# A change to a kernel

A Trainium2 kernel in raw Bass. Each change is traced through the code before it is run; then its result is given, and at the end why.

## The inputs

From the reference program:

~~~python
D_MODEL = 1024
BATCH = 1
SEQ = 256
DEPTH = 1
CHUNK = 64
D_SSM = D_MODEL // 2
SSM_GROUP = 16
N_GROUPS = D_SSM // SSM_GROUP
STATE = 64
N_HEADS = 8
HEAD_DIM = 64
D_ATTN = N_HEADS * HEAD_DIM
D_IN = D_SSM + 3 * D_ATTN
D_FF = 4 * D_MODEL
Q_BLOCK = 128
EPS = 1e-6
DT_MIN = 1e-3
DT_MAX = 1e-1
DEPTH_2 = 2
CONF_WIDTH = 512
CONF_KERNEL = 31
SC_WIDTH = 512
SC_KERNEL = 3
MLA_HEADS = 8
QK_NOPE = 64
QK_ROPE = 32
V_HEAD = 64
Q_LORA = 384
KV_LORA = 256
MLA_WIDTH = MLA_HEADS * V_HEAD
ROPE_THETA = 10000.0
N_BRANCH = 3
LN_EPS = 1e-5
RMS_EPS = 1e-6
DEEPNORM_ALPHA = (2 * DEPTH_2) ** 0.25
DEEPNORM_BETA = (8 * DEPTH_2) ** -0.25
ADA_SCALE = 0.5
IN_SIZES = (2 * CONF_WIDTH, CONF_WIDTH, 3 * SC_WIDTH, SC_WIDTH, Q_LORA, KV_LORA, QK_ROPE, MLA_WIDTH, N_BRANCH * D_MODEL)
D_IN_2 = 2 * CONF_WIDTH + CONF_WIDTH + 3 * SC_WIDTH + SC_WIDTH + Q_LORA + KV_LORA + QK_ROPE + MLA_WIDTH + N_BRANCH * D_MODEL
_drawn_inputs = setup_inputs
def setup_inputs(seed=0):
    out = dict(first_inputs(seed))
    for name, value in second_inputs(seed + 1).items():
        if name != "x":
            out[name + "_2"] = value
    return out
def setup_inputs(seed=0):
    import zlib
    import numpy as np
    out = dict(_drawn_inputs(seed))
    spreads = {}
    factors = {'norm_mix': 5.242,
     'A_re': 200.0,
     'A_im': 3.214,
     'log_dt': 3.423,
     'B_re': 4.565,
     'B_im': 4.572,
     'C_re': 4.59,
     'C_im': 4.588,
     'b_glu': 8.0,
     'b_gate': 8.0,
     'norm_mlp': 3.313,
     'norm_final': 2.754,
     'b_ada_2': 8.0,
     'conv_a_w_2': 3.494,
     'conv_a_b_2': 8.0,
     'ln_a_g_2': 8.0,
     'ln_a_b_2': 8.0,
     'w_a_out_2': 3.21,
     'q_norm_g_2': 8.0,
     'kv_norm_g_2': 8.0,
     'w_uq_2': 8.0,
     'w_ukv_2': 4.176,
     'w_c_out_2': 4.274}
    for name, (base, spread) in spreads.items():
        noise = np.random.default_rng([zlib.crc32(name.encode()), seed]).standard_normal(out[name].shape)
        drawn = base * np.exp(spread * noise) if base else spread * noise
        out[name] = __import__('jax').numpy.asarray(drawn.astype(out[name].dtype))
    for name, factor in factors.items():
        out[name] = (out[name] * factor).astype(out[name].dtype)
    return out
~~~

## The kernel

This version passes the check below. Parts that the changes do not touch are left out, as marked.

~~~python
import math
from contextlib import ExitStack
import numpy as np
import concourse.bass as bass
from concourse import mybir
F32 = mybir.dt.float32
F32R = mybir.dt.float32r
I32 = mybir.dt.int32
ALU = mybir.AluOpType
ACT = mybir.ActivationFunctionType
AX = mybir.AxisListType
P = 128
T = 256
D = 1024
KT = D // P
W = 512
WT = W // P
HEADS = 8
# ... lines 19 to 23 left out
CONV_PARTS = 8
CONV_STEP = -(-CONV_A // CONV_PARTS)
NOPE, ROPE = 64, 32
QK = NOPE + ROPE
QL, KVL = 384, 256
LAYERS = 2
# ... lines 30 to 32 left out
BIG = 3.0e38
A1, A2, AG = 0, W, 2 * W
# ... lines 35 to 54 left out
FINE, COARSE = 32, T // 32
POOL_LOW = [("gate", n) for n in range(2, 8)] + [(job, n) for job in ("ff1", "ff2") for n in range(2 * DFF // W)]
# ... lines 57 to 63 stand in the diff
LN2_HI, LN2_LO = 0.693359375, -2.12194440e-4
TWO_PI = (6.28125, 1.9350051879882812e-3, 3.0199159819e-7)
PI_IN = 3.1415925
ROUND = 12582912.0
def schedule():
    panels, order = [], []
    count = {"split": 0, "group": 0, "gt": 0}
    def panel(job, layer, n, name, row, col, kt, cols, groups, split=True):
        gt = None
        if job in ("cg", "ag", "bg", "merge0", "merge1", "merge2"):
            gt = count["gt"]
            count["gt"] += 1
        panels.append(dict(index=len(panels), job=job, layer=layer, n=n, name=name, row=row, col=col, kt=kt,
                           cols=cols, split=split, s=count["split"] if split else None, g=count["group"],
                           groups=groups, gt=gt))
        count["split"] += split
        count["group"] += groups
        order.append(("panel", len(panels) - 1, 0))
    def wide(job, layer, name, col, width, row=0):
        for n in range(width // 256):
            panel(job, layer, n, name, row, col + 256 * n, KT, 256, 1)
# ... lines 85 to 87 left out
    def step(kind, a=0, b=0):
        order.append((kind, a, b))
    def ada_panel(i):
        panel("ada", i // 12, i % 12, "w_ada_2", 0, 256 * (i % 12), KT, 256, 1, split=False)
# ... lines 92 to 94 left out
    def norm_steps(k, key, i):
        ada_panel(i)
        norm_sums(k, 3)
        step("ada_take", i)
        step("norm", k)
        ada_panel(i + 1)
        step("ada_turn", i)
        step("ada_take", i + 1)
        ada_panel(i + 2)
        step("ada_turn", i + 1)
        if k == 2:
            step("modulate", 0)
        step("split", key)
        step("ada_take", i + 2)
# ... lines 109 to 115 left out
    first = [(job, n) for job in ("ssm", "q", "k", "v") for n in range(2)]
    after = {0: ["s5_dt"], 1: ["s5_decay"], 2: ["s5_theta"], 3: ["s5_phase"], 4: ["s5_sines", "s5_factors", "s5_diag", "s5_base"]}
    for i, (job, n) in enumerate(first):
        panel(job, 0, n, "w_in", 0, 256 * i, KT, 256, 1)
        for kind in after.get(i, ()):
            step(kind)
    step("s5_turn")
    step("table", 0)
# ... lines 124 to 131 stand in the diff
            step("stick_weights", m - 1)
        if m < HEADS:
            step("stick_soft", m)
# ... lines 135 to 141 stand in the diff
            step("bu", 2 * m + 1)
        if 2 * m + 2 < PAIRS:
# ... lines 144 to 148 left out
        if m < HEADS:
            panel("gate", 0, m, "w_gate", 0, 256 * m, KT, 256, 1)
        if m:
            step("s5_out", m - 1)
        if m == HEADS:
            step("s5_y", WT - 1)
            step("s5_inner", WT - 1)
        if m < HEADS:
            step("state", 2 * m + 1)
        if m % 2 and f:
            step("s5_inner", f - 1)
        if m in (2, 4):
# ... lines 161 to 209 stand in the diff
                panel("ff2", 0, 2 * (c - 1) + n, "w_ff2", W * (c - 1), 512 * n, WT, 512, 2)
        if c == 2:
# ... lines 212 to 229 stand in the diff
        else:
# ... lines 231 to 240 stand in the diff
        step("rope_q", l)
        parts = iter(range(2 * CONV_PARTS))
        for _ in range(6):
            step("conv_a", l, next(parts))
        wide("cg", l, "w_in_2", CG, W)
        between = [(job, at, n) for job, at in (("xb", XB), ("gc", GC), ("gb", GB), ("bg", BG), ("ag", AG)) for n in range(2)]
        for h in range(HEADS + 2):
            if h < HEADS:
                step("scores", l, h)
            if 1 <= h <= HEADS:
# ... lines 251 to 260 stand in the diff
                step("conv_a", l, next(parts))
            if h == 8:
# ... lines 263 to 266 left out
        for part in parts:
            step("conv_a", l, part)
# ... lines 269 to 282 stand in the diff
        wide("merge0", l, "w_in_2", CM, D)
# ... lines 284 to 302 stand in the diff
            ada_panel(22)
            step("ada_turn", 21)
            step("ada_take", 22)
            step("ada_turn", 22)
            ada_panel(23)
        if l == 0:
            step("modulate", 1)
            step("split", ("u", 1))
            step("ada_take", 23)
# ... lines 312 to 326 left out
def build(nc, t, out, marks, dry):
    ctx = ExitStack()
    with ctx:
        sems = {}
        counts = {}
        def sem(name):
            if name not in sems:
                sems[name] = ctx.enter_context(nc.semaphore(name))
                counts[name] = 0
            return sems[name]
        def event(name, *key):
            s = sem(name)
            counts[name] += 1
            marks[(name, *key)] = counts[name]
            return s, 1
        def over(name, *key):
            sem(name)
            return 1 if dry and (name, *key) not in marks else marks[(name, *key)]
# ... lines 345 to 358 left out
            def event(self, name, *key):
                s, _ = event(name, *key)
                self.last = (s, counts[name])
                return s, 1
            def step(self):
                return self.event(self.own)
# ... lines 365 to 367 left out
        def sb(name, shape, dt=F32):
            return ctx.enter_context(nc.sbuf_tensor(name, shape, dt))
# ... lines 370 to 372 left out
        w_hi = sb("w_hi", [P, HL, SLOT], F32R)
        w_lo = sb("w_lo", [P, HL, SLOT], F32R)
        u_hi = sb("u_hi", [P, KT, T], F32R)
        u_lo = sb("u_lo", [P, KT, T], F32R)
        shared = nc.sbuf_base
        v_hi = [sb("va_hi", [P, WT, T], F32R), sb("vb_hi", [P, WT, T], F32R)]
        v_lo = [sb("va_lo", [P, WT, T], F32R), sb("vb_lo", [P, WT, T], F32R)]
        waves = nc.alloc_sbuf_tensor_at("waves", [P, 4 * WT, T], F32, offset=shared)
        h = sb("h", [P, KT, T])
        par = sb("par", [P, NPAR])
        ident = sb("ident", [P, P])
# ... lines 384 to 390 stand in the diff
        freq = sb("freq", [P, 2])
        pos = sb("pos", [P, T], I32)
        rows5 = sb("rows5", [P, 5 * T])
        nmean, cos_sin, sin_cos = (rows5[:, T * i:T * i + T] for i in range(3))
        rstd = rows5[:, 3 * T:5 * T].rearrange("p (a n) -> p a n", a=2)
        root = sb("root", [P, 2, T])
        silu_c = sb("silu_c", [P, KT])
        pick = sb("pick", [P, 1])
        ada = sb("ada", [P, LAYERS, 24])
        scale1 = sb("scale1", [P, KT])
        shift1 = sb("shift1", [P, KT])
# ... lines 402 to 422 left out
        tmp = cut(KT, T)
        gates = cut(16, T)
        ussm = cut(WT, T)
        q1 = cut(WT, T)
        k1 = cut(WT, T)
        v1 = cut(2, W)
# ... lines 429 to 438 left out
        ramp = cut(FINE)
        spare = cut(80)
# ... lines 441 to 448 stand in the diff
        swing = xs[:, 2:4].rearrange("p a b c -> p (a b c)")[:, 0:16 * (FINE + COARSE)].rearrange("p (a b) -> p a b", a=16)
        cross = rows5[:, 2 * T:4 * T].rearrange("p (a b c) -> p a b c", a=2, b=COARSE)
        wave = [[waves[:, WT * (2 * n + i):WT * (2 * n + i) + WT, :] for i in range(2)] for n in range(2)]
        ct_neg = [root[:, 0, :].rearrange("p (a b) -> p a b", a=2), rows5[:, 4 * T:5 * T].rearrange("p (a b) -> p a b", a=2)]
        yv = tmp[:, 0:4, :]
        yt = tmp[:, 4:8, :]
        y1 = tmp[:, 7, :]
        spot[0] = KT * T
        qf = cut(HEADS, T)
        kf = cut(HEADS, T)
# ... lines 459 to 468 left out
        soft = cut(2, 384)
# ... lines 470 to 477 left out
        p_bu, p_y, p_z, p_c, p_o, p_s = (bank(n) for n in ("p_bu", "p_y", "p_z", "p_c", "p_o", "p_s"))
# ... lines 479 to 487 left out
        def halves_of(q, tensor):
# ... lines 489 to 492 left out
            wide = QK if tensor is raw else P
# ... lines 494 to 532 left out
            return sem(name), over(name, ("lat_kv", key[1]) if key[0] == "lat" else key)
# ... lines 534 to 565 left out
        def _(pool):
# ... lines 567 to 574 left out
                               ).then_inc(sem("pos_landed"), 16)
# ... lines 576 to 582 stand in the diff
            pool.memset(rot[:, :], 0.0).then_inc(*c.step())
            pool.wait_ge(*c.last)
            pool.affine_select(out=ident[:, :], in_=ident[:, :], compare_op=ALU.not_equal, fill=1.0,
                                      base=0, pattern=[[-1, P]], channel_multiplier=1).then_inc(*c.step())
# ... lines 587 to 594 stand in the diff
                pool.affine_select(out=mask2[:, lo:lo + P], in_=mask2[:, lo:lo + P], compare_op=ALU.is_ge,
                                          fill=-BIG, base=0, pattern=[[-1, P]], channel_multiplier=1).then_inc(*c.step())
            half_rope = ROPE // 2
            for i in range(2):
                part = rot[NOPE:QK, ROPE * i:ROPE * i + ROPE]
                for sign, base in ((1.0 - 2 * (i == 0), -half_rope), (1.0 - 2 * (i == 1), half_rope)):
                    pool.wait_ge(*c.last)
                    pool.affine_select(out=part, in_=part, compare_op=ALU.not_equal, fill=sign, base=base,
                                       pattern=[[-1, ROPE]], channel_multiplier=1).then_inc(*c.step())
# ... lines 604 to 619 left out
            def panel(p, _):
                low_halves(next_splits(p, ahead))
            def s5_diag(_, __):
# ... lines 623 to 625 left out
                wide = [P, 16, 16]
# ... lines 627 to 630 left out
                for comp, (x, y, op) in enumerate(((bre, bim, ALU.subtract), (bim, bre, ALU.add))):
# ... lines 632 to 635 left out
                    for g2 in range(2):
                        rows = slice(64 * g2, 64 * g2 + 64)
                        dst = bd[rows, comp, :].rearrange("p (r g c) -> p r g c", r=16, g=2)[:, :, g2, :]
# ... lines 639 to 646 left out
            def table(f, _):
                if f == 0:
                    pool.wait_ge(sem("base"), over("base"))
                if f >= 2:
                    pool.wait_ge(sem("state"), over("state", FOUR * (f - 2) + FOUR - 1))
                for half in range(2):
                    pairs = slice(FOUR * f + 2 * half, FOUR * f + 2 * half + 2)
                    wide = [P, 2, COARSE, FINE]
# ... lines 655 to 667 left out
                pool.wait_ge(sem("k_roped"), over("k_roped", l))
# ... lines 669 to 674 left out
        def _(act):
            c = Count("act")
            ahead = [0]
            def fn(out_, in_, func, **kw):
                act.wait_ge(*c.last)
                return act.activation(out_, in_, func, **kw)
# ... lines 681 to 700 left out
            def square_root(key, region, mean_of, eps, which=0):
                act.wait_ge(sem("stats"), over("stats", ("lat", key[1]) if key[0] in ("lat_q", "lat_kv") else key))
                if key[0] != "norm" or key[1]:
                    act.wait_ge(sem("rstd"), over("rstd", ROOTS[ROOTS.index(key) - 1]))
                fn(root[:, which, :], p_s[:, region * T:region * T + T], ACT.Sqrt, bias=eps,
                   scale=1.0 / mean_of).then_inc(*c.event("root", key))
            def split(key, _):
# ... lines 708 to 710 left out
                if isinstance(key, tuple) and key[0] == "u":
                    l = key[1]
                    act.wait_ge(sem("scale1"), over("scale1", l))
                    for j in range(KT):
# ... lines 715 to 718 left out
                        fn(u_hi[:, j, :], h[:, j, :], ACT.Identity, bias=shift1[:, j:j + 1],
                           scale=scale1[:, j:j + 1]).then_inc(*(c.event("hi", key, j // 2) if j % 2 else c.step()))
# ... lines 721 to 723 left out
                for j, (a, b) in enumerate(o["pieces"]):
                    if o["ready"] == "rows":
                        act.wait_ge(sem("rows"), over("rows", key, j))
                    elif o["ready"]:
                        act.wait_ge(sem("gt_used"), over("gt_used", find(o["ready"], key[1], j if len(o["pieces"]) > 1 else 1)["gt"]))
                    fn(o["hi"][:, a:b, :], o["src"][:, a:b, :], ACT.Copy).then_inc(*c.event("hi", key, j))
            def norm_squares(k, j):
# ... lines 731 to 735 left out
                fn(tmp[:, 2 * j:2 * j + 2, :], h[:, 2 * j:2 * j + 2, :], ACT.Square).then_inc(*c.event("squares", ("norm", k), j))
            def norm(k, _):
                square_root(("norm", k), 0, D, RMS_EPS)
# ... lines 739 to 744 stand in the diff
                q = PANELS[p]
# ... lines 746 to 750 left out
                elif job == "q":
                    take(g, q1[:, 2 * n:2 * n + 2, :], both, scale=DH ** -0.5)
                elif job == "k":
                    take(g, k1[:, 2 * n:2 * n + 2, :], both)
                elif job == "v":
                    take(g, v1[:, :, 256 * n:256 * n + 256], both)
                elif job == "gate":
# ... lines 758 to 760 left out
                    fn(gates[:, 2 * n, :], both[:, 0, :], ACT.Sigmoid, bias=col("b_gate", 2 * n)).then_inc(*c.step())
                    take(g, gates[:, 2 * n + 1, :], both[:, 1, :], ACT.Sigmoid, bias=col("b_gate", 2 * n + 1))
                elif job == "glu":
                    for i in range(2):
                        b = pair(pg[(g + i) % 2][:, :])
                        act.wait_ge(sem("groups"), g + i + 1)
                        act.wait_ge(sem("lo"), over("lo", "y", 0))
                        fn(yt[:, 2 * i, :], b[:, 0, :], ACT.Sigmoid, bias=col("b_glu", 2 * i)).then_inc(*c.step())
                        take(g + i, yt[:, 2 * i + 1, :], b[:, 1, :], ACT.Sigmoid, bias=col("b_glu", 2 * i + 1))
                elif job == "ff1":
# ... lines 771 to 775 left out
                    fn(tmp[:, f2:f2 + 2, :], tmp[:, f:f + 2, :], ACT.Square).then_inc(*c.step())
# ... lines 777 to 779 left out
                    fn(v_hi[(ch + 1) % 2][:, 2 * (n % 2):2 * (n % 2) + 2, :], tmp[:, f2:f2 + 2, :], ACT.Copy).then_inc(*c.event("ff_hi", n))
# ... lines 781 to 799 left out
                elif job in ("cg", "ag", "bg"):
                    gt_free(q["gt"])
                    act.wait_ge(sem("groups"), g + 1)
                    fn(gtmp[:, q["gt"] % 2, :], pg[g % 2][:, :], ACT.Sigmoid).then_inc(*c.event("sigmoid", q["gt"]))
# ... lines 804 to 823 left out
            def s5_sines(_, __):
                act.wait_ge(sem("angle"), over("angle"))
                fn(small[:, 20:22, :], small[:, 18:20, :], ACT.Sin).then_inc(*c.event("sines"))
                act.wait_ge(sem("phase"), over("phase"))
                fn(swing, phase, ACT.Sin, scale=0.5).then_inc(*c.step())
                fn(fine[:, 1], phase[:, :, 0:FINE], ACT.Sin).then_inc(*c.step())
                fn(coarse[:, 1], phase[:, :, FINE:], ACT.Sin).then_inc(*c.step())
                fn(swing, swing, ACT.Square).then_inc(*c.event("half_squares"))
            def s5_turn(_, __):
                act.wait_ge(sem("bt_ps"), over("bt_ps"))
                for k, b in enumerate((p_bu, p_z)):
                    fn(bt[:, k, :, :], b[:, :].rearrange("p (a n) -> p a n", a=4), ACT.Copy).then_inc(*c.event("bt", k))
            def s5_y(f, _):
                act.wait_ge(sem("y_rows"), over("y_rows", f))
                fn(y1, yv[:, f, :], ACT.Square).then_inc(*c.event("y_sq", f))
            def s5_inner(f, _):
# ... lines 840 to 857 stand in the diff
                    act.wait_ge(sem("o_stick"), over("o_stick", hd))
                    fn(context1[:, i, :], p_o[:, T * (i % 2):T * (i % 2) + T], ACT.Copy).then_inc(*c.event("ctx", i))
            def rope_tables(_, __):
                act.wait_ge(sem("rope_angle"), over("rope_angle"))
                fn(cos_sin[QK:P], sin_cos[QK:P], ACT.Sin).then_inc(*c.step())
                fn(sin_cos[NOPE:QK], sin_cos[NOPE:QK], ACT.Sin).then_inc(*c.step())
                fn(nmean[NOPE:P], nmean[NOPE:P], ACT.Sin).then_inc(*c.event("rope_sines"))
            def prescale(l, _):
                act.wait_ge(sem("rows"), over("rows", ("u", l), 3))
                fn(h[:, :, :], h[:, :, :], ACT.Copy, scale=ALPHA).then_inc(*c.event("alpha_h", l))
            def latent_sums(l, _):
                fn(lat_sq[:, 0:3, :], q_lat, ACT.Square).then_inc(*c.step())
                fn(lat_sq[:, 3:5, :], kv_lat, ACT.Square).then_inc(*c.event("squares", ("lat", l)))
# ... lines 871 to 873 left out
            def scores(l, hd):
                b = hd % 2
                act.wait_ge(sem("nmax"), over("nmax", l, hd))
                for tt, (lo, hi) in enumerate(((0, P), (P, 3 * P))):
                    fn(soft[:, b, lo:hi], soft[:, b, lo:hi], ACT.Exp,
                       bias=nmax[:, b, tt:tt + 1], scale=SCALE2, accum_out=sums[:, b, tt:tt + 1]).then_inc(*c.event("probs", l, hd, tt))
            def turn(l, hd):
                act.wait_ge(sem("turned"), over("turned", l, hd))
                fn(soft_t[:, hd % 2, :], p_c[:, 0:384], ACT.Copy).then_inc(*c.event("probs_t", l, hd))
            def ln_a_var(l, _):
                act.wait_ge(sem("centred_a"), over("centred_a", l))
                fn(tmp[:, 0:4, :], acc, ACT.Square).then_inc(*c.event("squares", ("var_a", l)))
                square_root(("var_a", l), 1, W, LN_EPS)
            def ln_a_out(l, _):
                for j in range(WT):
                    act.wait_ge(sem("a_affine"), over("a_affine", l, j))
                    fn(tmp[:, j, :], acc[:, j, :], ACT.Sigmoid).then_inc(*c.event("a_sig", l, j))
            def ln_centre(l, _):
                for j in range(4):
                    act.wait_ge(sem("centred"), over("centred", l, j))
                    fn(tmp[:, 2 * j:2 * j + 2, :], h[:, 2 * j:2 * j + 2, :], ACT.Square).then_inc(*c.event("squares", ("var", l), j))
            def ln(l, _):
                square_root(("var", l), 1, D, LN_EPS)
            def ln_affine(l, _):
                for j in range(KT):
                    if l < LAYERS - 1:
                        act.wait_ge(sem("rows"), over("rows", ("u", l + 1), j // 2))
                        fn(h[:, j, :], h[:, j, :], ACT.Identity, bias=rest_b[:, j:j + 1],
                           scale=rest_g[:, j:j + 1]).then_inc(*(c.event("alpha_h", l + 1) if j == KT - 1 else c.step()))
                    else:
                        act.wait_ge(sem("ln_rows"), over("ln_rows", l, j // 2))
                        fn(h[:, j, :], h[:, j, :], ACT.Identity,
                           bias=col(("ln_b", l), j), scale=col(("ln_g", l), j)).then_inc(*c.event("affine", l, j))
            steps = dict(split_ahead=split_ahead, silu=silu, norm_squares=norm_squares, norm=norm, ada_take=ada_take, ln_centre=ln_centre,
                         ln_affine=ln_affine, split=split, panel=panel, gate_ahead=gate_ahead, s5_sines=s5_sines, s5_turn=s5_turn, s5_y=s5_y, s5_inner=s5_inner,
                         stick_scores=stick_scores, stick_weights=stick_weights, stick_out=stick_out,
# ... lines 910 to 916 left out
        def _(dve):
# ... lines 918 to 933 left out
            def tt(out_, a, b, op):
                dve.wait_ge(*c.last)
                return dve.tensor_tensor(out_, a, b, op)
# ... lines 937 to 939 left out
            def stt(out_, a, s, b, op0, op1):
                dve.wait_ge(*c.last)
                return dve.scalar_tensor_tensor(out=out_, in0=a, scalar=s, in1=b, op0=op0, op1=op1)
# ... lines 943 to 963 left out
            def norm(k, _):
# ... lines 965 to 970 left out
                for j in range(KT):
                    dve.wait_ge(*before)
                    dst = tmp[:, j, :] if k < 2 else h[:, j, :]
# ... lines 974 to 1059 left out
            def turns(angle, dst, k):
                ts(k, angle, 1.0 / (2 * math.pi), ROUND, ALU.mult, ALU.add).then_inc(*c.step())
                ts(k, k, -ROUND, None, ALU.add).then_inc(*c.step())
                stt(dst, k, -TWO_PI[0], angle, ALU.mult, ALU.add).then_inc(*c.step())
                stt(dst, k, -TWO_PI[1], dst, ALU.mult, ALU.add).then_inc(*c.step())
                stt(dst, k, -TWO_PI[2], dst, ALU.mult, ALU.add).then_inc(*c.step())
                ts(dst, dst, -PI_IN, PI_IN, ALU.max, ALU.min).then_inc(*c.step())
            def gate_ahead(p, _):
                low_halves(next_splits(p, ahead))
            def state(r, _):
# ... lines 1070 to 1072 left out
                first, second = states[2 * r % 8], states[(2 * r + 1) % 8]
# ... lines 1074 to 1077 left out
                tt(first, bank_, spread(sine, P, 2, T), ALU.mult).then_inc(*c.step())
                tt(bank_, bank_, spread(cosine, P, 2, T), ALU.mult).then_inc(*c.step())
                tt(bank_[:, 0, :], bank_[:, 0, :], first[:, 1, :], ALU.add).then_inc(*c.step())
                tt(bank_[:, 1, :], bank_[:, 1, :], first[:, 0, :], ALU.subtract).then_inc(*c.step())
# ... lines 1082 to 1085 left out
                tt(first, bank_, spread(cosine, P, 2, T), ALU.mult).then_inc(*c.step())
                tt(second, bank_, spread(sine, P, 2, T), ALU.mult).then_inc(*c.event("state", r))
            def s5_y(f, _):
                dve.wait_ge(sem("cx"), over("cx", 2 * f + 1))
                stt(yv[:, f, :], ussm[:, f, :], col("D_skip", f),
                    p_y[:, T * (f % 2):T * (f % 2) + T], ALU.mult, ALU.add).then_inc(*c.event("y_rows", f))
            def s5_inner(f, _):
                dve.wait_ge(sem("y_sq"), over("y_sq", f))
                ts(y1, y1, 0.044715, 1.0, ALU.mult, ALU.add).then_inc(*c.step())
                tt(y1, y1, yv[:, f, :], ALU.mult).then_inc(*c.event("y_inner", f))
# ... lines 1096 to 1117 stand in the diff
                dve.wait_ge(sem("c_sig"), over("c_sig"))
                dve.tensor_reduce(pick[:, :], ident[:, 0:P:32], AX.X, ALU.add).then_inc(*c.step())
                tt(silu_c[:, :], silu_c[:, :], col("c", 0, KT), ALU.mult).then_inc(*c.event("silu_c"))
# ... lines 1121 to 1124 left out
            def panel(p, _):
# ... lines 1126 to 1146 left out
                elif job == "ff1":
# ... lines 1148 to 1150 left out
                    dve.tensor_scalar(tmp[:, f:f + 2, :], both, 0.0, None, ALU.max).then_inc(*c.bank_free(g))
# ... lines 1152 to 1165 left out
                elif job in ("cg", "ag", "bg"):
                    dve.wait_ge(sem("sigmoid"), over("sigmoid", q["gt"]))
                    dst = {"cg": cgate, "ag": agate}[job][:, 2 * n:2 * n + 2, :] if job != "bg" else gt
# ... lines 1169 to 1215 left out
            def modulate_columns(l, _):
                gain, bias = col(("ln_g", l - 1), 0, KT), col(("ln_b", l - 1), 0, KT)
# ... lines 1218 to 1245 left out
            def conv_a(l, part):
                tiles = (2 * (part // CONV_PARTS), 2 * (part // CONV_PARTS) + 1)
                first = CONV_STEP * (part % CONV_PARTS)
# ... lines 1249 to 1295 left out
            def ln_a_var(l, _):
                invert(("var_a", l))
                tt(acc, acc, spread(rstd[:, 0, :], P, WT, T), ALU.mult).then_inc(*c.step())
# ... lines 1299 to 1301 left out
            def ln_a_out(l, _):
                dve.wait_ge(sem("a_sig"), over("a_sig", l, WT - 1))
                tt(acc, acc, tmp[:, 0:4, :], ALU.mult).then_inc(*c.step())
# ... lines 1305 to 1312 left out
            def ln(l, _):
                invert(("var", l))
                before = c.last
                for j in range(4):
                    dve.wait_ge(*before)
                    dve.tensor_tensor(h[:, 2 * j:2 * j + 2, :], h[:, 2 * j:2 * j + 2, :], spread(rstd[:, 0, :], P, 2, T),
                                      ALU.mult).then_inc(*c.event("ln_rows", l, j))
# ... lines 1320 to 1326 stand in the diff
                         ln_a_out=ln_a_out, ln_centre=ln_centre, ln=ln)
            for kind, a, b in ORDER:
# ... lines 1329 to 1331 left out
        def _(pe):
# ... lines 1333 to 1358 left out
            def panel(p, _):
# ... lines 1360 to 1380 left out
                    waits = {a: (sem("lo"), over("lo", key, j)) for j, (a, b) in enumerate(o["pieces"])} if key not in begun else {}
                    begun.add(key)
                    xh, xl = o["hi"], o["lo"]
                if job == "v":
                    wh, wl = slot(w_hi, q), slot(w_lo, q)
                    group_start(g)
                    for tt in range(2):
                        for k in range(KT):
                            tok = slice(P * tt, P * tt + P)
                            dst = pg[g % 2][:, T * tt:T * tt + T]
# ... lines 1391 to 1397 left out
                elif job == "ukv":
# ... lines 1399 to 1401 left out
                    for tt in range(2):
                        group_start(g + 4 + tt)
                        dst = pg[(g + tt) % 2][:, :].rearrange("p (h m) -> p h m", h=HEADS)
# ... lines 1405 to 1415 left out
            def sum_piece(key, src, j, region):
                if j == 0 and SUMS.index(key):
                    pe.wait_ge(*sums_before(key))
                for i in (2 * j, 2 * j + 1):
                    ins = pe.matmul(p_s[:, region * T:region * T + T], ones[:, :], src[:, i, :], start=i == 0, stop=i == KT - 1)
                if j == 3:
                    ins.then_inc(*event("stats", key))
            def norm_sums(k, j):
                pe.wait_ge(sem("squares"), over("squares", ("norm", k), j))
                sum_piece(("norm", k), tmp, j, 0)
# ... lines 1426 to 1440 stand in the diff
                    at = 2 * i + j
                    ins = pe.matmul(ps[:, at:at + 1], root[:, 1, P * j:P * j + P], pick[:, :], start=True, stop=True)
                ins.then_inc(*event("ada_turned", i))
            def s5_turn(_, __):
                pe.wait_ge(sem("const"), over("const", "all"))
                pe.wait_ge(sem("b_diag"), over("b_diag", 1, 1))
                for comp, b in enumerate((p_bu, p_z)):
# ... lines 1448 to 1464 left out
            def s5_out(j, _):
# ... lines 1466 to 1470 left out
                for i in range(4):
                    for r in (2 * j, 2 * j + 1):
                        rows = slice(32 * (r % FOUR), 32 * (r % FOUR) + 32)
                        first, second = states[2 * r % 8], states[(2 * r + 1) % 8]
                        c_re, c_im, c_neg = ct[:, 0, f, rows], ct[:, 1, f, rows], ct_neg[f // 2][:, f % 2, rows]
# ... lines 1476 to 1504 stand in the diff
                return pe.matmul(p_o[rows, at + P:at + T], values[:, 1, DH * hd:DH * hd + DH], weights[:, T:T + P],
                                 start=False, stop=True)
            def stick_out(hd, _):
                pe.wait_ge(sem("w_stick"), over("w_stick", hd))
                for s, v in emptied(groups_of("v")):
# ... lines 1510 to 1516 stand in the diff
                sum_tiles(("lat", l), lat_sq[:, 3:5, :], 2, 1).then_inc(*event("stats", ("lat", l)))
            def rope_k(l, _):
                for s, v in emptied(groups_of("k_rope", l)):
                    pe.wait_ge(s, v)
                pe.matmul(p_y[NOPE:P, 0:T], rot[NOPE:QK, :], kpe[NOPE:QK, :], start=True, stop=True).then_inc(*event("rotated", l))
            def scores(l, hd):
                pe.wait_ge(sem("roped"), over("roped", l))
                pe.wait_ge(sem("k_spread"), over("k_spread", l))
                for s, v in emptied(groups_of("ukv", l)):
# ... lines 1526 to 1539 stand in the diff
            def context(l, hd):
                pe.wait_ge(sem("probs_t"), over("probs_t", l, hd))
# ... lines 1542 to 1544 left out
                elif l:
                    pe.wait_ge(sem("rows"), over("rows", ("c", l - 1), 0))
                else:
                    pe.wait_ge(sem("ctx"), over("ctx", 3))
                weighted_values(v2, soft_t[:, hd % 2, :], hd).then_inc(*event("o2", l, hd))
# ... lines 1550 to 1552 left out
            def ln_a_var(l, _):
                pe.wait_ge(sem("squares"), over("squares", ("var_a", l)))
                sum_tiles(("var_a", l), tmp[:, 0:4, :], WT, 1).then_inc(*event("stats", ("var_a", l)))
# ... lines 1556 to 1564 left out
            steps = dict(norm_sums=norm_sums, panel=panel, ada_turn=ada_turn, s5_turn=s5_turn, bu=bu, s5_out=s5_out,
                         stick_scores=stick_scores, stick_fails=stick_fails, stick_out=stick_out,
# ... lines 1567 to 1589 left out
    rows = np.zeros((P, 1), np.float32)
# ... lines 1591 to 1624 left out
~~~

## The check

Each version is built for the chip and then run in the instruction-level simulator with its race detector on. The run must end, and the outputs must be finite and agree with the reference within bounds. A version can fail by a data race, a semaphore race, a deadlock, NaN or inf, wrong values, a read of memory that it has not written, or a refusal by the build. The simulator fills memory that was never written with NaN and refuses most reads of bytes that still belong to an earlier tile.

## Change 1, to the kernel above

~~~diff
--- before.py
+++ after.py
@@ -57,7 +57,8 @@
 TWICE = ("uq", "k_rope")
 def twice(cols):
     return cols // QK * P
-ADA_PARTS = ((0, 14), (14, 17), (17, 20), (20, 24))
+ADA_PARTS = ((0, 5), (5, 8), (8, 11), (11, 20), (20, 24))
+ADA_LATE = 11
 RAW = 4
 HL = 3
 SLOT = 2048
@@ -124,8 +125,6 @@
     step("table", 1)
     step("bu", 0)
     step("stick_scores", 0)
-    ada_panel(0)
-    step("ada_take", 0)
     for m in range(HEADS + 1):
         f = m // 2
         if m:
@@ -135,7 +134,6 @@
             step("state", 2 * m)
             step("gate_ahead", len(panels))
             step("stick_fails", m)
-        step("ada_turn", m)
         if m + 1 < HEADS:
             step("stick_scores", m + 1)
         if m < HEADS:
@@ -161,49 +159,46 @@
             step("table", f + 1)
         if m:
             step("stick_out", m - 1)
-        if m < HEADS:
-            ada_panel(m + 1)
-            step("ada_take", m + 1)
     step("split", "ctx")
-    ada_panel(9)
-    step("ada_take", 9)
+    ada_panel(0)
+    step("ada_take", 0)
     step("s5_gelu", WT - 1)
     step("split", "y")
     panel("up_attn", 0, 0, "w_up_attn", 0, 0, WT, 512, 2)
-    step("ada_turn", 9)
-    ada_panel(10)
-    step("ada_take", 10)
+    step("ada_turn", 0)
+    ada_panel(1)
+    step("ada_take", 1)
     panel("up_attn", 0, 1, "w_up_attn", 0, 512, WT, 512, 2)
-    step("ada_turn", 10)
+    step("ada_turn", 1)
     half("glu", 0, "w_glu", W)
-    ada_panel(11)
+    ada_panel(2)
     step("glu_mul")
     step("split", "yg")
-    step("ada_take", 11)
-    step("ada_turn", 11)
+    step("ada_take", 2)
+    step("ada_turn", 2)
     half("up_ssm", 0, "w_up_ssm", D)
-    ada_panel(12)
+    ada_panel(3)
     step("split", "u1")
-    step("ada_take", 12)
+    step("ada_take", 3)
     for n in range(4):
         panel("out", 0, n, "w_out", 0, 256 * n, KT, 256, 1)
         if n < 2:
-            step("ada_turn", 12 + n)
+            step("ada_turn", 3 + n)
         if n == 0:
-            ada_panel(13)
-            step("ada_take", 13)
+            ada_panel(4)
+            step("ada_take", 4)
         if n == 1:
             step("ada_end", 0)
         if n:
             norm_sums(1, n - 1)
-    norm_steps(1, "u2", 14)
+    norm_steps(1, "u2", 5)
     chunks = DFF // W
     for c in range(chunks + 1):
         if c < chunks:
             for n in range(2):
                 panel("ff1", 0, 2 * c + n, "w_ff1", 0, W * c + 256 * n, KT, 256, 1)
                 if (c, n) == (0, 0):
-                    step("ada_turn", 16)
+                    step("ada_turn", 7)
                     step("ada_end", 1)
         if c >= 1:
             for n in range(2):
@@ -212,18 +207,20 @@
             step("rope_tables")
     for j in range(3):
         norm_sums(2, j)
-    norm_steps(2, ("u", 0), 17)
+    norm_steps(2, ("u", 0), 8)
     for l in range(LAYERS):
         panel("q_lat", l, 0, "w_in_2", 0, CQ, KT, 256, 1)
         if l == 0:
-            step("ada_turn", 19)
+            step("ada_turn", 10)
             step("ada_end", 2)
         else:
             step("ada_turn", 23)
-            step("ada_end", 3)
+            step("ada_end", 4)
         panel("q_lat", l, 1, "w_in_2", 0, CQ + 256, KT, 128, 1)
         panel("kv_lat", l, 0, "w_in_2", 0, CKV, KT, 256, 1)
         panel("k_rope", l, 0, "w_in_2", 0, CKR + ROPE - QK, KT, QK, 1)
+        if l == 0:
+            ada_panel(11)
         step("latent_sums", l)
         if l == 0:
             step("prescale", l)
@@ -231,10 +228,18 @@
             step("ln_affine", l - 1)
         step("latent_norm", l)
         step("rope_k", l)
+        if l == 0:
+            step("ada_take", 11)
+            ada_panel(12)
         wide("a2", l, "w_in_2", A2, W)
+        if l == 0:
+            step("ada_turn", 11)
+            step("ada_take", 12)
         step("split", ("ql", l))
         step("split", ("kvl", l))
         wide("a1", l, "w_in_2", A1, W)
+        if l == 0:
+            step("ada_turn", 12)
         for n in range(2):
             panel("uq", l, n, "w_uq_2", 0, 4 * QK * n, QL // P, 4 * QK, 2)
         panel("ukv", l, 0, "w_ukv_2", 0, 0, KVL // P, 1024, 6)
@@ -251,10 +256,15 @@
                 step("normalise", l, h - 1)
             job, at, n = between[h]
             panel(job, l, n, "w_in_2", 0, at + 256 * n, KT, 256, 1)
+            if l == 0 and h in (1, 2, 3):
+                ada_panel(12 + h)
+                step("ada_take", 12 + h)
             if 1 <= h <= HEADS:
                 step("turn", l, h - 1)
             if h >= 2:
                 step("context", l, h - 2)
+            if l == 0 and h in (1, 2, 3):
+                step("ada_turn", 12 + h)
             if h == 3:
                 step("conv_b", l)
             elif h < 5:
@@ -269,14 +279,33 @@
         for n in range(4):
             panel("merge1", l, n, "w_in_2", 0, CM + D + 256 * n, KT, 256, 1)
             if n == 1:
+                if l == 0:
+                    ada_panel(16)
+                    step("ada_take", 16)
+                    ada_panel(17)
                 step("ln_a_mean", l)
+                if l == 0:
+                    step("ada_turn", 16)
+                    step("ada_take", 17)
             if n == 3:
+                if l == 0:
+                    step("ada_turn", 17)
+                    ada_panel(18)
+                    step("ada_take", 18)
                 step("ln_a_var", l)
+        if l == 0:
+            ada_panel(19)
         half("branch2", l, "w_c_out_2", D)
+        if l == 0:
+            step("ada_turn", 18)
+            step("ada_take", 19)
         for n in range(4):
             panel("merge2", l, n, "w_in_2", 0, CM + 2 * D + 256 * n, KT, 256, 1)
             if n == 0:
                 step("ln_a_out", l)
+                if l == 0:
+                    step("ada_turn", 19)
+                    step("ada_end", 3)
             if n == 1:
                 step("split", ("a", l))
         half("branch0", l, "w_a_out_2", D)
@@ -284,19 +313,19 @@
         step("split", ("m", l))
         if l == 0:
             step("modulate_columns", 1)
+            ada_panel(20)
+            step("ada_take", 20)
         for n in range(4):
             panel("w_o", l, n, "w_o_2", 0, 256 * n, KT, 256, 1)
             if n:
                 step("ln_mean", l, n - 1)
+            elif l == 0:
+                step("ada_turn", 20)
         if l == 0:
-            ada_panel(20)
+            ada_panel(21)
         step("ln_mean", l, 3)
-        if l == 0:
-            step("ada_take", 20)
         step("ln_centre", l)
         if l == 0:
-            ada_panel(21)
-            step("ada_turn", 20)
             step("ada_take", 21)
         step("ln", l)
         if l == 0:
@@ -384,7 +413,7 @@
         ones = sb("ones", [P, P])
         ntri = sb("ntri", [P, P])
         nones = sb("nones", [P, P])
-        mask1 = sb("mask1", [P, 384])
+        odd_z = sb("odd_z", [P, 384])
         neg1 = sb("neg1", [P, 384])
         mask2 = sb("mask2", [P, 384])
         rot = sb("rot", [P, 2 * ROPE])
@@ -441,8 +470,9 @@
         xs = cut(4, 2, T)
         states = [xs[:, i] for i in range(4)] + [merged[:, 4:6, :], merged[:, 6:8, :], pair(state6), pair(rows5[:, 0:2 * T])]
         stick_w = cut(2, 384)
-        stick_z = tmp[:, 4:7, :].rearrange("p a n -> p (a n)").rearrange("p (a n) -> p a n", a=2)
-        stick = [stick_z[:, 0], stick_z[:, 1], stick_w[:, 0], stick_w[:, 1]]
+        stick_t = tmp[:, 4:7, :].rearrange("p a n -> p (a n)").rearrange("p (a n) -> p a n", a=2)
+        stick_s = stick_t[:, 0]
+        stick_z = [stick_t[:, 1], odd_z[:, :]]
         context1 = merged[:, 0:4, :]
         fine = gates[:, 12:16, :].rearrange("p a n -> p (a n)").rearrange("p (a b c) -> p a b c", a=2, b=16)
         phase = xs[:, 0:2].rearrange("p a b c -> p (a b c)")[:, 0:16 * (FINE + COARSE)].rearrange("p (a b) -> p a b", a=16)
@@ -576,7 +606,6 @@
             pool.memset(ones[:, :], 1.0).then_inc(*c.event("const", "ones"))
             pool.memset(nones[:, :], -1.0).then_inc(*c.step())
             pool.memset(ident[:, :], 0.0).then_inc(*c.step())
-            pool.memset(mask1[:, :], 1.0).then_inc(*c.step())
             pool.memset(neg1[:, :], 0.0).then_inc(*c.step())
             pool.memset(mask2[:, :], 0.0).then_inc(*c.step())
             pool.memset(ntri[:, :], -1.0).then_inc(*c.step())
@@ -587,8 +616,6 @@
             pool.affine_select(out=ntri[:, :], in_=ntri[:, :], compare_op=ALU.is_ge, fill=0.0,
                                       base=0, pattern=[[-1, P]], channel_multiplier=1).then_inc(*c.step())
             for lo, w in ((0, 256), (256, 128)):
-                pool.affine_select(out=mask1[:, lo:lo + w], in_=mask1[:, lo:lo + w], compare_op=ALU.is_gt,
-                                          fill=0.0, base=0, pattern=[[1, w]], channel_multiplier=-1).then_inc(*c.step())
                 pool.affine_select(out=neg1[:, lo:lo + w], in_=neg1[:, lo:lo + w], compare_op=ALU.is_gt,
                                           fill=-BIG, base=0, pattern=[[1, w]], channel_multiplier=-1).then_inc(*c.step())
             for lo in (0, 256):
@@ -739,6 +766,8 @@
             def ada_take(i, _):
                 if i:
                     act.wait_ge(sem("ada_turned"), over("ada_turned", i - 1))
+                if i == ADA_LATE:
+                    act.wait_ge(sem("rstd"), over("rstd", ("lat_kv", 0)))
                 g = find("ada", i // 12, i % 12)["g"]
                 take(g, root[:, 1, :], pg[g % 2][:, 0:256])
             def panel(p, _):
@@ -840,18 +869,19 @@
                 act.wait_ge(sem("y_inner"), over("y_inner", f))
                 fn(y1, y1, ACT.Sigmoid, scale=2 * math.sqrt(2 / math.pi)).then_inc(*c.event("y_sig", f))
             def stick_scores(hd, _):
-                act.wait_ge(sem("z"), over("z", hd))
+                act.wait_ge(sem("masked"), over("masked", hd))
                 if hd == 0:
                     act.preload_act_table_set("natural_log_exp_and_others")
                 else:
-                    act.wait_ge(sem("soft"), over("soft", hd - 1))
-                fn(stick[0], p_z[:, 0:384], ACT.Abs).then_inc(*c.step())
-                fn(stick[0], stick[0], ACT.Exp, scale=-1.0).then_inc(*c.step())
-                fn(stick[0], stick[0], ACT.Ln, bias=1.0).then_inc(*c.event("log1p", hd))
+                    act.wait_ge(sem("fails"), over("fails", hd - 1))
+                fn(stick_s, stick_z[hd % 2], ACT.Abs).then_inc(*c.step())
+                fn(stick_s, stick_s, ACT.Exp, scale=-1.0).then_inc(*c.step())
+                fn(stick_s, stick_s, ACT.Ln, bias=1.0).then_inc(*c.event("log1p", hd))
             def stick_weights(hd, _):
                 act.preload_act_table_set("natural_log_exp_and_others")
                 act.wait_ge(sem("logw"), over("logw", hd))
-                fn(stick[2 + hd % 2], stick[2 + hd % 2], ACT.Exp).then_inc(*c.event("w_stick", hd))
+                fn(stick_w[:, hd % 2], stick_w[:, hd % 2], ACT.Relu, scale=-1.0).then_inc(*c.step())
+                fn(stick_w[:, hd % 2], stick_w[:, hd % 2], ACT.Exp, scale=-1.0).then_inc(*c.event("w_stick", hd))
             def stick_out(hd, _):
                 if hd % 2:
                     i = hd // 2
@@ -1096,22 +1126,24 @@
             def s5_gelu(f, _):
                 dve.wait_ge(sem("y_sig"), over("y_sig", f))
                 tt(yv[:, f, :], yv[:, f, :], y1, ALU.mult).then_inc(*(c.event("rows", "y", 0) if f == WT - 1 else c.step()))
+            def stick_scores(hd, _):
+                dve.wait_ge(sem("z"), over("z", hd))
+                tt(stick_z[hd % 2], p_z[:, 0:384], neg1[:, :], ALU.add).then_inc(*c.event("masked", hd))
             def stick_soft(hd, _):
                 dve.wait_ge(sem("log1p"), over("log1p", hd))
-                stt(stick[1], p_z[:, 0:384], 0.0, stick[0], ALU.max, ALU.add).then_inc(*c.step())
-                tt(stick[1], stick[1], mask1[:, :], ALU.mult).then_inc(*c.event("soft", hd))
+                stt(stick_s, stick_z[hd % 2], 0.0, stick_s, ALU.max, ALU.add).then_inc(*c.event("soft", hd))
             def stick_weights(hd, _):
                 dve.wait_ge(sem("fails"), over("fails", hd))
                 if hd >= 2:
                     dve.wait_ge(sem("o_stick"), over("o_stick", hd - 2))
-                stt(stick[2 + hd % 2], p_c[:, 0:384], 0.0, neg1[:, :], ALU.min, ALU.add).then_inc(*c.event("logw", hd))
+                tt(stick_w[:, hd % 2], p_c[:, 0:384], stick_z[hd % 2], ALU.add).then_inc(*c.event("logw", hd))
             def ada_end(part, _):
                 first, end = ADA_PARTS[part]
                 dve.wait_ge(sem("ada_turned"), over("ada_turned", end - 1))
                 for l in range(LAYERS):
                     a, b = max(2 * first, 24 * l), min(2 * end, 24 * l + 24)
                     if a < b:
-                        ps = p_z[:, 384 + a:384 + b] if part == 0 else p_c[:, a:b]
+                        ps = (p_y if first >= ADA_LATE else p_z)[:, 384 + a:384 + b]
                         tt(ada[:, l, a - 24 * l:b - 24 * l], ps, col(("b_ada", l), a - 24 * l, b - a),
                            ALU.add).then_inc(*(c.event("ada", part) if b == 2 * end else c.step()))
             def silu(_, __):
@@ -1320,7 +1352,7 @@
             dve.wait_ge(sem("const"), over("const", "all"))
             steps = dict(split_ahead=split_ahead, silu=silu, norm=norm, split=split, panel=panel, s5_dt=s5_dt, s5_decay=s5_decay, s5_theta=s5_theta, s5_phase=s5_phase, s5_factors=s5_factors, s5_base=s5_base, gate_ahead=gate_ahead, state=state, s5_y=s5_y,
                          s5_inner=s5_inner, s5_gelu=s5_gelu,
-                         stick_soft=stick_soft, stick_weights=stick_weights,
+                         stick_scores=stick_scores, stick_soft=stick_soft, stick_weights=stick_weights,
                          ada_end=ada_end, glu_mul=glu_mul, rope_tables=rope_tables, modulate=modulate, modulate_columns=modulate_columns,
                          latent_norm=latent_norm, rope_k=rope_k, rope_q=rope_q, conv_a=conv_a, conv_b=conv_b, scores=scores,
                          normalise=normalise, context=context, ln_a_mean=ln_a_mean, ln_a_var=ln_a_var,
@@ -1426,15 +1458,13 @@
             def ada_turn(i, _):
                 q = find("ada", i // 12, i % 12)
                 part = next(k for k, (a, b) in enumerate(ADA_PARTS) if i < b)
-                ps = p_z[:, 384:512] if part == 0 else p_c
-                if part == 0:
-                    pe.wait_ge(sem("soft"), over("soft", min(i, HEADS - 1)))
-                elif i == ADA_PARTS[1][0]:
+                ps = (p_y if i >= ADA_LATE else p_z)[:, 384:512]
+                if i == 0:
                     pe.wait_ge(sem("logw"), over("logw", HEADS - 1))
-                elif part > 1 and i == ADA_PARTS[part][0]:
+                elif i == ADA_LATE:
+                    pe.wait_ge(sem("k_roped"), over("k_roped", 0))
+                elif i == ADA_PARTS[part][0]:
                     pe.wait_ge(sem("ada"), over("ada", part - 1))
-                    if part == 3:
-                        pe.wait_ge(sem("probs_t"), over("probs_t", 0, HEADS - 1))
                 for s, v in emptied([q["g"]]):
                     pe.wait_ge(s, v)
                 for j in range(2):
@@ -1476,29 +1506,22 @@
                         part = ((c_re, first[:, 0, :]), (c_neg, second[:, 1, :]), (c_im, second[:, 0, :]), (c_im, first[:, 1, :]))[i]
                         ins = pe.matmul(p_y[rows, T * (f % 2):T * (f % 2) + T], *part, start=i == 0, stop=i == 3)
                 ins.then_inc(*event("cx", j))
-            def qk(dst, hd, stop):
-                rows, f = slice(64 * (hd % 2), 64 * (hd % 2) + 64), hd // 2
-                pe.matmul(dst[:, 0:T], k1[rows, f, 0:P], q1[rows, f, :], start=True, stop=stop)
-            def qk_rest(dst, hd, stop):
-                rows, f = slice(64 * (hd % 2), 64 * (hd % 2) + 64), hd // 2
-                return pe.matmul(dst[:, T:T + P], k1[rows, f, P:T], q1[rows, f, P:T], start=True, stop=stop)
             def stick_scores(hd, _):
                 for s, v in emptied(groups_of("q") + groups_of("k")):
                     pe.wait_ge(s, v)
                 pe.wait_ge(sem("bt"), over("bt", 1))
                 if hd:
-                    pe.wait_ge(sem("soft"), over("soft", hd - 1))
-                qk(p_z, hd, True)
-                qk_rest(p_z, hd, True).then_inc(*event("z", hd))
+                    pe.wait_ge(sem("masked"), over("masked", hd - 1))
+                rows, f = slice(64 * (hd % 2), 64 * (hd % 2) + 64), hd // 2
+                pe.matmul(p_z[:, 0:T], k1[rows, f, 0:P], q1[rows, f, :], start=True, stop=True)
+                pe.matmul(p_z[:, T:T + P], k1[rows, f, P:T], q1[rows, f, P:T], start=True, stop=True).then_inc(*event("z", hd))
             def stick_fails(hd, _):
                 pe.wait_ge(sem("soft"), over("soft", hd))
                 if hd:
                     pe.wait_ge(sem("logw"), over("logw", hd - 1))
-                qk(p_c, hd, False)
-                pe.matmul(p_c[:, 0:T], ntri[:, :], stick[1][:, 0:T], start=False, stop=False)
-                pe.matmul(p_c[:, P:T], nones[:, :], stick[1][:, T:T + P], start=False, stop=True)
-                qk_rest(p_c, hd, False)
-                pe.matmul(p_c[:, T:T + P], ntri[:, :], stick[1][:, T:T + P], start=False, stop=True).then_inc(*event("fails", hd))
+                pe.matmul(p_c[:, 0:T], ntri[:, :], stick_s[:, 0:T], start=True, stop=False)
+                pe.matmul(p_c[:, P:T], nones[:, :], stick_s[:, T:T + P], start=False, stop=True)
+                pe.matmul(p_c[:, T:T + P], ntri[:, :], stick_s[:, T:T + P], start=True, stop=True).then_inc(*event("fails", hd))
             def weighted_values(values, weights, hd):
                 rows, at = slice(64 * (hd % 2), 64 * (hd % 2) + 64), T * (hd // 2 % 2)
                 pe.matmul(p_o[rows, at:at + T], values[:, 0, DH * hd:DH * hd + DH], weights[:, 0:T], start=True, stop=False)
@@ -1510,7 +1533,7 @@
                     pe.wait_ge(s, v)
                 if hd >= 2:
                     pe.wait_ge(sem("ctx"), over("ctx", hd // 2 - 1))
-                weighted_values(v1, stick[2 + hd % 2], hd).then_inc(*event("o_stick", hd))
+                weighted_values(v1, stick_w[:, hd % 2], hd).then_inc(*event("o_stick", hd))
             def latent_sums(l, _):
                 pe.wait_ge(sem("squares"), over("squares", ("lat", l)))
                 sum_tiles(("lat", l), lat_sq[:, 0:3, :], 3, 0)
@@ -1526,14 +1549,14 @@
                     pe.wait_ge(s, v)
                 if hd:
                     pe.wait_ge(sem("nmax"), over("nmax", l, hd - 1))
+                elif l == 0:
+                    pe.wait_ge(sem("ada"), over("ada", 2))
                 pe.matmul(p_z[:, 0:P], qf[:, hd, 0:P], kf[:, hd, 0:P], start=True, stop=True)
                 pe.matmul(p_z[:, P:3 * P], qf[:, hd, P:T], kf[:, hd, :], start=True, stop=True).then_inc(*event("scores", l, hd))
             def turn(l, hd):
                 pe.wait_ge(sem("probs_n"), over("probs_n", l, hd))
                 if hd:
                     pe.wait_ge(sem("probs_t"), over("probs_t", l, hd - 1))
-                else:
-                    pe.wait_ge(sem("ada"), over("ada", 2 + l))
                 for i in range(3):
                     ins = pe.transpose(p_c[:, P * i:P * i + P], soft[:, hd % 2, P * i:P * i + P], ident[:, :])
                 ins.then_inc(*event("turned", l, hd))
~~~

### Trace

1. The diff, in order.
- `ADA_PARTS` goes from four parts to five: (0,5), (5,8), (8,11), (11,20), (20,24). `ADA_LATE = 11` is new.
- `schedule`: ada panels leave the head loop. Panels 0 to 4 run around up_attn/glu/out, 5 to 7 and 8 to 10 in `norm_steps`, and 11 and 12 in the latent phase of layer 0. Panels 13 to 15 fall in heads 1 to 3, 16 to 19 around merge1/branch2, and 20 and 21 around w_o.
- `mask1` becomes `odd_z`, and its Pool memset and selects go. `stick` becomes `stick_s`, `stick_z[2]` and `stick_w`.
- ACT: `ada_take` gains a wait on `rstd`. `stick_scores` waits for `masked` and `fails`. `stick_weights` gains a Relu.
- DVE: new `stick_scores` (`masked`), changed `stick_soft`/`stick_weights`; `ada_end` reads p_z or p_y.
- PE: `ada_turn` writes p_z or p_y columns 384 up. `stick_fails` loses its qk matmuls. `scores` gains a wait and `turn` loses one.

2. Part arithmetic. `ada_end(3)` takes first=11, end=20. For l=0, a=22 and b=24, a plain step. For l=1, a=24 and b=40 = 2*end, so the event fires. Part 4 gives 40 to 48. The columns reach 384+48=432, below 512. Every index 0 to 23 has one panel, one take and one turn as far as printed. The counts agree.

3. Stick arithmetic. z' = z + neg1 is z where kept and about -3e38 where masked. Abs gives 3e38, Exp(-x) gives 0, Ln(1) gives 0, and max(z',0)+0 gives 0, so masked entries add nothing, as the `mask1` product did. The logw sum is fails + z', finite near -3e38. Relu with scale -1 and then Exp with scale -1 computes exp(min(x,0)); the masked result is 0. `min` is preserved, and no inf appears because only one -3e38 is added.

4. Stick buffers. `stick_s` is one buffer: can ACT overwrite it for head hd while PE reads it for hd-1? ACT waits `over("fails", hd - 1)`, incremented by the last matmul of `stick_fails`, and matmuls complete in program order. `stick_z[hd % 2]` is rewritten by DVE at head hd; its hd-2 readers are ACT Abs, ordered by DVE's wait on `log1p`, and DVE's own `soft` and `logw`. DVE step order puts scores(m+1) after weights(m-1). The `c.last` chain in `tt` closes this.

5. `stick_fails` flags. `p_c[:, 0:T]` has start=True, then `p_c[:, P:T]` accumulates on columns whose bits are set, stop=True. The last matmul, `p_c[:, T:T + P]` with start=True, clears the bank's bits, not its data, and the first group is already finished. The earlier qk terms are now supplied by z' in `stick_weights`. The values hold.

6. p_z and p_c handovers. `ada_turn(0)` waits logw 7, and DVE's last p_z read (`masked` 7) precedes that through the chain. Turns 5 and 8 wait `ada` 0 and 1. `scores` at l=0, hd=0 waits `ada` 2 before writing p_z. For `turn(0, 0)`, PE has already waited on logw 7, the last p_c read; for `turn(1, 0)`, `context(0, 7)` waited on probs_t. The dropped wait is covered.

7. p_y. Turn 11 waits `k_roped` 0 and turn 20 waits `ada` 3. In layer 1, `rope_k` writes p_y while nothing printed in it waits for `ada` 4, DVE's read of the same bank. Its order depends on who empties k_rope and on when DVE makes that panel's low weight halves, and those lines are left out. It stays possible only.

8. root[:,1]. `ada_take(11)` waits `rstd` of ("lat_kv", 0), after the reader of that half; later takes wait `ada_turned(i-1)`. The root of lat_kv at l=1 needs stats issued by PE after turn 23. That is ordered.

9. Group banks with the moved panels. Each ada panel has groups=1 and its output is `pg[g % 2]`, two banks. Does any ada group stay untaken across two later groups? Number ada 11 as G. In layer 0 the printed order after k_rope (G-1) is:
- `ada_panel(11)`: G
- latent_sums, prescale, latent_norm, rope_k: no groups
- `ada_take(11)`
- `ada_panel(12)`: G+1
- `wide("a2", l, "w_in_2", A2, W)`: 512//256 = 2 panels, G+2 and G+3
- `ada_turn(11)`, `ada_take(12)`.

10. a2 n=0 uses the bank of G. Its emptying by `ada_take(11)` needs rstd of lat_kv, whose stats PE issued earlier, so it proceeds. a2 n=1 is G+3 and uses the bank of G+1, which holds ada 12. Its only reader and emptier is `take(g, root[:, 1, :], pg[g % 2][:, 0:256])` in `ada_take(12)`.

11. `ada_take(12)` begins with `act.wait_ge(sem("ada_turned"), over("ada_turned", i - 1))`, i=12, so it needs `ada_turned` 11. PE increments that in `ada_turn(11)`, which its one in-order stream reaches only after a2 n=1. Thus PE at G+3 waits for ACT to empty G+1, and the take that empties it waits for a PE instruction behind G+3. The cycle holds whichever engine empties a2. The body of `group_start` is left out, but two banks serving all groups require it to wait for group g-2 to be emptied; without that the bank would be overwritten unread.

12. Is this a pattern that already existed? In `norm_steps` panel i+1 is followed by turn i and take i+1 with no weight panel between. In the old head loop, take follows panel directly. The unchanged text supplies no instance of two groups between an ada panel and its take.

13. Remaining places. Heads 1 to 3 take directly after the panel. Ada 17 is taken after ln_a_mean with no panel between. Ada 19 is followed by `half("branch2", ...)`, whose panels carry two groups each where `half`'s analogues are printed, and only then by turn 18 and take 19. That is the same cycle again, later. Ada 20 and 21 are followed by no two groups before their takes.

14. Weighing. The layer-0 cycle at a2 n=1 is met on every schedule; the p_y question of layer 1 lies beyond it and is only possible. The forecast is that the kernel stops with PE waiting for the bank of ada 12 and ACT waiting for `ada_turned` 11. The remaining doubt is the unprinted `group_start` and any unprinted reordering of the step list.

Verdict before the run: it deadlocks (chance of passing: 10 in 100).

### Result

The version deadlocked.

~~~text
DeadlockException: Deadlock detected!
simulate(): machine quiescent with 41 timeline(s) still parked — deadlock:
  core 0 I-1527: parked on SemWait { wait: SyncWait { sync_type: semaphore, id: 112, ant_name: Some("groups"), wait_mode: sem_ge_imm, wait_value: Some(97), wait_reg: None }, receive_overhead_ns: 4 }
  core 0 I-218: parked on SemWait { wait: SyncWait { sync_type: semaphore, id: 110, ant_name: Some("raw_free2"), wait_mode: sem_ge_imm, wait_value: Some(16), wait_reg: None }, receive_overhead_ns: 0 }
  core 0 I-3688: parked on SemWait { wait: SyncWait { sync_type: semaphore, id: 134, ant_name: Some("hi"), wait_mode: sem_ge_imm, wait_value: Some(20), wait_reg: None }, receive_overhead_ns: 11 }
  core 0 I-696: parked on SemWait { wait: SyncWait { sync_type: semaphore, id: 127, ant_name: Some("k_roped"), wait_mode: sem_ge_imm, wait_value: Some(2), wait_reg: None }, receive_overhead_ns: 35 }
  core 0 I-8926: parked on SemWait { wait: SyncWait { sync_type: semaphore, id: 136, ant_name: Some("bank_free0"), wait_mode: sem_ge_imm, wait_value: Some(48), wait_reg: None }, receive_overhead_ns: 29 }
[cut]
~~~

## Trying a fix

Step 11 found this cycle. By count ada 12 is group 94 and the second a2 panel is group 96, matching `bank_free0` at 48 and `groups` at 97; `ada_take(12)` is its emptier. Step 13's branch2 twin needs the same cure: turn and take before the weight panels. The message is cut.

~~~diff
--- before.py
+++ after.py
@@ -232,8 +232,7 @@
             step("ada_take", 11)
             ada_panel(12)
-        wide("a2", l, "w_in_2", A2, W)
-        if l == 0:
             step("ada_turn", 11)
             step("ada_take", 12)
+        wide("a2", l, "w_in_2", A2, W)
         step("split", ("ql", l))
         step("split", ("kvl", l))
@@ -296,8 +295,7 @@
         if l == 0:
             ada_panel(19)
-        half("branch2", l, "w_c_out_2", D)
-        if l == 0:
             step("ada_turn", 18)
             step("ada_take", 19)
+        half("branch2", l, "w_c_out_2", D)
         for n in range(4):
             panel("merge2", l, n, "w_in_2", 0, CM + 2 * D + 256 * n, KT, 256, 1)
~~~

PE now issues turns 11 and 18 before any group that needs the banks of ada 12 and ada 19, so both takes can run. Turn 11 still waits for `k_roped` 0, which DVE gives from a step placed earlier. Panel order and group numbers stay the same. The remaining risk is a fault that the deadlock hid, above all layer 1's `rope_k` writing `p_y` beside `ada_end(4)`, or an unprinted user of that bank. Chance of passing: 80 in 100.

The patched version passed the check.

The run confirms both moves in the simulator, with no fault behind them; the patched version was not run on a chip. The patch cures the circular wait and keeps the change. In return, turns 11 and 18 no longer have the a2 and branch2 panels ahead of them in PE's stream. The branch2 hunk was not tested alone. The count of groups in the try takes `half` and `DFF`, which are left out, on likelihood.

## Why change 1 failed

With two group banks, a group can start only when the group two before it has been emptied, so that emptying may not depend on the waiting group or on a PE instruction behind it. The rule follows from in-order instruction streams and the `bank_free` waits. Before the change, layer 0's latent and branch2 phases held no ada panels, so no such take existed there. A chip would hang too (not run): these are real semaphore waits.

The trace in hindsight. The forecast was right, and by the true cause. Steps 9 to 11 decided it, and they hold.

Step 11 inferred the body of `group_start`, which is left out; the parked `bank_free0` wait bears out that it waits for group g-2. The printed part of the message does not show a wait for `ada_turned`: ACT is parked ahead of `ada_take(12)`, at the take of the second a2 panel (`groups` at 97); that `ada_take(12)` itself needs `ada_turned` 11 is read from the code, and the patched run agrees with it. Step 13's second cycle, at ada 19, follows from the printed steps if `half`, which is left out, gives branch2 at least two groups. The patched version moves turn 18 and take 19 ahead of `half("branch2", ...)`; no failing run reached that place. Step 7's doubt about p_y in layer 1 rested on left-out lines. The patched version leaves those lines as they are and met no race in the simulator, which settles nothing about the chip.

To carry over. When panels that share two PSUM banks are moved in a schedule, count the groups between each panel and the step that empties it. If a second group falls between them, check that neither the emptying step nor any step ahead of it on its engine waits for anything that the matmul engine issues from that group on.
